# A change to a kernel

A Trainium2 kernel in raw Bass. Each change is traced through the code before it is run; then its result is given, and at the end why.

## The inputs

From the reference program:

~~~python
D_MODEL = 1024
BATCH = 1
SEQ = 512
DEPTH = 2
DEC_BATCH = 1
DEC_SEQ = 32
PAST_LEN = 256
CHUNK = 64
Q_BLOCK = 128
N_HEADS = 8
HEAD_DIM = 64
V_DIM = 2 * HEAD_DIM
ATTN_QK = N_HEADS * HEAD_DIM
ATTN_V = N_HEADS * V_DIM
D_LRU = D_MODEL
LRU_BLOCKS = 16
LRU_BW = D_LRU // LRU_BLOCKS
CONV_W = 4
LRU_C = 8.0
D_FF = 4 * D_MODEL
EPS = 1e-6
NEG = -1e30
IN_SIZES = (ATTN_QK, ATTN_QK, ATTN_QK, ATTN_QK, ATTN_V, D_LRU, D_LRU, D_MODEL, D_MODEL)
D_IN = 4 * ATTN_QK + ATTN_V + 2 * D_LRU + 2 * D_MODEL
kernel_name = "hybrid_diffattn_rglru_streaming_step"
_drawn_inputs = setup_inputs
def setup_inputs(seed: int = 0) -> dict:
    key = jax.random.key(seed)
    ks = jax.random.split(key, 32)
    f32 = jnp.float32
    nrm = lambda k, s, sc: jax.random.normal(k, s, f32) * sc
    gain = lambda k, s: 1.0 + 0.05 * jax.random.normal(k, s, f32)
    u = jax.random.uniform(ks[20], (DEPTH, D_LRU), f32, 0.9, 0.999)
    a_base = u ** (1.0 / LRU_C)
    lru_lambda = jnp.log(a_base) - jnp.log1p(-a_base)
    return {
        'x_prompt': nrm(ks[0], (BATCH, SEQ, D_MODEL), 1.0),
        'x_sample': nrm(ks[1], (DEC_BATCH, DEC_SEQ, D_MODEL), 1.0),
        'cache_k': nrm(ks[2], (DEPTH, DEC_BATCH, PAST_LEN, 2 * N_HEADS, HEAD_DIM), 1.0),
        'cache_v': nrm(ks[3], (DEPTH, DEC_BATCH, PAST_LEN, N_HEADS, V_DIM), 1.0),
        'state_conv': nrm(ks[4], (DEPTH, DEC_BATCH, CONV_W - 1, D_LRU), 1.0),
        'state_lru': nrm(ks[5], (DEPTH, DEC_BATCH, D_LRU), 0.5),
        'w_in': nrm(ks[6], (DEPTH, D_MODEL, D_IN), D_MODEL ** -0.5),
        'lambda_q1': nrm(ks[7], (DEPTH, HEAD_DIM), 0.1),
        'lambda_k1': nrm(ks[8], (DEPTH, HEAD_DIM), 0.1),
        'lambda_q2': nrm(ks[9], (DEPTH, HEAD_DIM), 0.1),
        'lambda_k2': nrm(ks[10], (DEPTH, HEAD_DIM), 0.1),
        'g_sub': gain(ks[11], (DEPTH, V_DIM)),
        'conv_w': nrm(ks[12], (DEPTH, CONV_W, D_LRU), CONV_W ** -0.5),
        'conv_b': nrm(ks[13], (DEPTH, D_LRU), 0.01),
        'w_rg': nrm(ks[14], (DEPTH, LRU_BLOCKS, LRU_BW, LRU_BW), LRU_BW ** -0.5),
        'b_rg': nrm(ks[15], (DEPTH, D_LRU), 0.01),
        'w_ig': nrm(ks[16], (DEPTH, LRU_BLOCKS, LRU_BW, LRU_BW), LRU_BW ** -0.5),
        'b_ig': nrm(ks[17], (DEPTH, D_LRU), 0.01),
        'lru_lambda': lru_lambda,
        'w_branch_attn': nrm(ks[18], (DEPTH, ATTN_V, D_MODEL), ATTN_V ** -0.5),
        'w_branch_lru': nrm(ks[19], (DEPTH, D_LRU, D_MODEL), D_LRU ** -0.5),
        'w_out': nrm(ks[21], (DEPTH, D_MODEL, D_MODEL), D_MODEL ** -0.5),
        'w_up': nrm(ks[22], (DEPTH, D_MODEL, D_FF), D_MODEL ** -0.5),
        'w_down': nrm(ks[23], (DEPTH, D_FF, D_MODEL), D_FF ** -0.5),
        'g_mix_pre': gain(ks[24], (DEPTH, D_MODEL)),
        'g_mix_post': gain(ks[25], (DEPTH, D_MODEL)),
        'g_mlp_pre': gain(ks[26], (DEPTH, D_MODEL)),
        'g_mlp_post': gain(ks[27], (DEPTH, D_MODEL)),
    }
def setup_inputs(seed=0):
    import zlib
    import numpy as np
    out = dict(_drawn_inputs(seed))
    spreads = {}
    factors = {'lambda_q2': 3.328, 'b_rg': 29.665, 'b_ig': 8.0}
    for name, (base, spread) in spreads.items():
        noise = np.random.default_rng([zlib.crc32(name.encode()), seed]).standard_normal(out[name].shape)
        drawn = base * np.exp(spread * noise) if base else spread * noise
        out[name] = __import__('jax').numpy.asarray(drawn.astype(out[name].dtype))
    for name, factor in factors.items():
        out[name] = (out[name] * factor).astype(out[name].dtype)
    return out
~~~

## The kernel

This version passes the check below. Parts that the changes do not touch are left out, as marked.

~~~python
import math
from contextlib import ExitStack
import concourse.bass as bass
from concourse import mybir
P = 128
ALU = mybir.AluOpType
ACT = mybir.ActivationFunctionType
F32 = mybir.dt.float32
F32R = mybir.dt.float32r
EPS = 1e-6
NHEAD = 8
HD = 64
# ... lines 13 to 15 left out
KT = 8
NS = 32
NP_ = 512
NT = NS + NP_
HT = NT // 2
# ... lines 21 to 26 left out
WR = 4
TL = 144
T_GB, T_WA, T_WL, T_WO, T_MLP = 48, 56, 64, 72, 80
# ... lines 30 to 39 left out
def need(eng, sem, value, first=False):
    if first or isinstance(value, int) and value <= 0:
# ... lines 42 to 57 stand in the diff
        base = (nc.sbuf_base + 31) // 32 * 32
        arena = {}
        def at(name, shape, dt, offset):
# ... lines 61 to 63 left out
            assert offset + size <= nc.sbuf_usable_end, (name, offset + size)
            arena[name] = (offset, size)
            return nc.alloc_sbuf_tensor_at(name, shape, dt, offset=offset)
        top = [base]
        def room(nbytes):
            o = top[0]
            top[0] += (nbytes + 31) // 32 * 32
            assert top[0] <= nc.sbuf_usable_end, top[0] - nc.sbuf_usable_end
# ... lines 72 to 77 left out
        def sem(name):
            return ctx.enter_context(nc.semaphore(name))
        TILE = NT * 4
        X = sb("X", [P, KT, NT])
        W_RAW_AT = room(WR * KT * P * 4)
        w_raw = at("w_raw", [P, WR, KT, P], F32, W_RAW_AT)
        w_lo = at("w_lo", [P, WR, KT, P], F32R, W_RAW_AT)
        W_HI_AT = room(2 * KT * P * 4)
        S_AT = room(14592)
        w_hi = at("w_hi", [P, 5, KT, P], F32R, W_HI_AT)
# ... lines 88 to 161 left out
        PJ = ctx.enter_context(nc.psum_tensor("PJ", [P, 2, 2, 512], F32))
        PX = ctx.enter_context(nc.psum_tensor("PX", [P, 4, 512], F32))
        w_landed = [sem(f"w_landed{i}") for i in range(WR + 1)]
        w_hi_ready, w_lo_ready, tile_done, evacuated = map(sem, ("w_hi_ready", "w_lo_ready", "tile_done", "evacuated"))
# ... lines 166 to 202 left out
        def out_bank(grp, half):
            if grp in (1, 2):
                return PX[:, 2, :] if (grp, half) == (1, 0) else PJ[:, 1, 0, :] if (grp, half) == (1, 1) else PX[:, 3 * half, :]
# ... lines 206 to 211 stand in the diff
            return first_lo if n.slot == WR else w_lo[:, n.slot, :, :]
        def mixer_tile(l, first, r, j):
            return TileNo(TL * l + first + 4 * r + j, j, deep=True, apart=2 * l + 1)
        def pair_tile(l, p, i):
            n = TL * l + 12 * p + i
# ... lines 217 to 223 stand in the diff
            if i < 2:
                return TileNo(TL * l + T_GB + i, i, apart=2 * l + 1)
            return TileNo(TL * l + T_GB + i, i % WR, deep=True, apart=2 * l + 1)
        def out_tile(l, i):
# ... lines 228 to 235 stand in the diff
        def x_count(S):
            return 10 * (S - 1)
# ... lines 238 to 267 left out
            return GA[:, 2 * p:2 * p + 2, :].rearrange("p a b -> p (a b)")[:, 0:4 * 256].rearrange("p (g c) -> p g c", g=4)
# ... lines 269 to 275 stand in the diff
            return PX[:, b, :] if g == 4 else PX[:, 2 + b, :] if g == 3 else PJ[:, g - 1, b, :]
# ... lines 277 to 283 left out
                          A[name].rearrange("l o d -> (l o) d") if name == "state_lru" else A[name]).then_inc(landed, 16)
# ... lines 285 to 290 stand in the diff
            return A["w_down"].rearrange("l (c h k p) (m n) -> l c h m p k n", c=2, h=2, p=P, n=P)[l, c, half, m]
        block = ctx.enter_context(nc.Block())
        @block.sync
        def _(sp):
            def load_x(g):
                if g == 0:
# ... lines 297 to 314 stand in the diff
                for first, name, block in ((T_GB, "w_in", 48), (T_WA, "w_branch_attn", 0), (T_WL, "w_branch_lru", 0), (T_WO, "w_out", 0)):
                    with sp.Fori(0, KT // WR) as r:
                        for j in range(WR):
# ... lines 318 to 328 stand in the diff
                            load(mlp_tile(l, c, 4 * r, j), columns("w_up", l, 16 * c + 4 * r + j))
                    with sp.Fori(0, 4) as r:
                        for j in range(WR):
                            load(mlp_tile(l, c, 16 + 4 * r, j), down_source(l, c, j % 2, 2 * r + j // 2))
            for g in range(3):
                load_x(g)
            for i in range(WR + 1):
                load_apart(pair_tile(0, 0, i), pair_source(0, 0, i))
# ... lines 337 to 339 left out
            for l in range(DEPTH):
                load_layer(l)
# ... lines 342 to 350 stand in the diff
                to = out["y_sample"][0] if g == 0 else out["y_prompt"][0, P * (g - 1):P * g, :]
                sp.dma_start(to, y_out[0:NS if g == 0 else P, g, :, :].rearrange("p a b -> p (a b)")).then_inc(out_stored, 16)
            sp.wait_ge(out_stored, 16 * 5)
        @block.gpsimd
        def _(pool):
            pool.memset(ident[:], 0.0).then_inc(const_step, 1)
            pool.wait_ge(const_step, 1)
            pool.affine_select(out=ident[:], in_=ident[:], compare_op=ALU.not_equal, fill=1.0, base=0,
                               pattern=[[-1, P]], channel_multiplier=1).then_inc(ident_ready, 1)
            pool.iota(bias_p[:, 1, :], [[-1, NP_]], base=NP_ - P, channel_multiplier=1,
                      allow_small_or_imprecise_dtypes=True).then_inc(const_step, 1)
            pool.iota(bias_s[:, 1, :], [[-1, NKS]], base=PAST, channel_multiplier=1,
# ... lines 363 to 460 left out
        def _(pe):
# ... lines 462 to 468 left out
            def gemm(n, src, k0, buf, free, first=True, end=True, ks=range(KT), waits=None):
                if ks[0] == 0:
                    tile_in(n)
                    need(pe, evacuated, free)
                for k in ks:
                    if waits is not None:
                        pe.wait_ge(waits[0], waits[1] + k)
                    w = (w_hi[:, n.hi, k, :], low(n)[:, k, :])
                    for a, b in ((0, 0), (0, 1), (1, 0)):
                        for half in range(2):
                            mm = pe.matmul(PJ[:, buf, half, 0:HT], w[a], src[b][:, k0 + k, HT * half:HT * half + HT],
                                           start=first and k == 0 and a + b == 0, stop=end and k == KT - 1 and a == 1)
                if ks[-1] == KT - 1:
                    mm.then_inc(tile_done, 1)
            H = (h_hi, h_lo)
            def half_gemm(n, src, k0, o, h, ks, first=True, end=True):
                for k in ks:
                    w = (w_hi[:, n.hi, k, :], low(n)[:, k, :])
                    for a, b in ((0, 0), (0, 1), (1, 0)):
                        mm = pe.matmul(o, w[a], src[b][:, k0 + k, HC[h]], start=first and k == 0 and a + b == 0, stop=end and k == KT - 1 and a == 1)
                return mm
            def half_sum(bank, src, start=True, stop=True):
                return pe.matmul(PX[:, bank, 0:src.shape[-1]], ones[:], src, start=start, stop=stop)
            def x_sums(l, h, ks):
                for k in ks:
                    pe.wait_ge(xsq_ready, 10 * l + 5 * h + (1, 2, 3, 3, 4, 4, 5, 5)[k])
                    mm = half_sum(h, Y[:, k, HC[h]], k == 0, k == KT - 1)
                if ks[-1] == KT - 1:
                    mm.then_inc(x_ssq, 1)
# ... lines 498 to 517 left out
            def trio(S, tiles):
                l = S // 2
                n, n1, n2 = tiles
                for h in range(2):
                    for k in range(KT):
# ... lines 523 to 527 left out
                        mm = half_gemm(n, H, 0, trio_bank(0, h), h, (k,))
                        if h == 1 and k == KT - 1:
                            mm.then_inc(tile_done, 1)
                        if k == 0 and S > 0:
                            if h == 0:
                                tile_in(n1)
# ... lines 534 to 536 left out
                        elif k == 0 and h == 0:
                            tile_in(n1)
# ... lines 539 to 551 stand in the diff
                        if S == 0 and h == 0 and k in (0, 2):
                            turn_x(3 + k // 2)
# ... lines 554 to 559 left out
                        if h == 1 and S % 2 == 0 and k < 4:
                            x_sums(l, 0, (2 * k, 2 * k + 1))
# ... lines 562 to 573 stand in the diff
                for half in range(2):
                    mm = pe.matmul(PX[:, bank + half, 0:HT], ones[:], src[:, HT * half:HT * half + HT], start=True, stop=True)
                return mm
            def gates(l, p, u):
# ... lines 578 to 580 left out
                need(pe, lru_act, 5 * g2, first=p + u == 0)
# ... lines 582 to 590 left out
            def turn_k(l, p, m):
                g = 4 * l + p
                n = TileNo(TL * l, 0) + 12 * p + 2 + m
                pe.wait_ge(evacuated, n.value + 1)
                need(pe, k_staged, 2 * g + m, first=p + m == 0)
# ... lines 596 to 601 left out
            def turn_past(l, p):
                g = 4 * l + p
                pe.wait_ge(past_landed, 48 * (g + 1))
                need(pe, pt_lo_ready, NU * g, first=p == 0)
                for m in range(2):
                    for a in range(2):
                        mm = pe.transpose(PX[:, 2, 256 * m + P * a:256 * m + P * a + P], pk_raw[:, a, m, :], ident[:])
# ... lines 609 to 617 stand in the diff
                        pe.wait_ge(evacuated, n.value - (3 if p == 0 else 1))
                    if grp == 0:
                        pe.wait_ge(evacuated, n.value)
                    at_ = PJ[:, 1, 0, 0:256] if grp == 0 else PJ[:, 0, (grp - 1) // 2, 256 * ((grp - 1) % 2):][:, 0:256]
                    o = at_.rearrange("p (u c) -> p u c", u=2)
                    for k in range(KT):
                        w = (his[:, :, k, :], los[:, :, k, :])
                        for a, b in ((0, 0), (0, 1), (1, 0)):
                            mm = pe.matmul(o, H[a][:, k, cols(grp)], w[b], start=k == 0 and a + b == 0, stop=k == KT - 1 and a == 1)
                    if grp in (2, 4):
                        mm.then_inc(v_bank_done, 1)
                    if grp == 0:
                        mm.then_inc(tile_done, 2)
# ... lines 631 to 675 left out
            def weigh_v(l, p, t):
# ... lines 677 to 683 left out
                need(pe, o_placed, NU * g + t, first=p + t == 0)
# ... lines 685 to 687 left out
                for i, u in enumerate(heads):
                    for kt in kts:
                        o = turned_block(t, i, kt)
                        for a, b in ((0, 0), (0, 1), (1, 0)):
                            if qs > 0:
                                v, pt = V[a][:, 1 + kt, u, :], PT[b][:, o]
                            elif kt < 2:
# ... lines 695 to 697 left out
                            mm = pe.matmul(PX[:, 3, w * i:w * i + w], v, pt, start=kt == 0 and a + b == 0, stop=kt == kts[-1] and a == 1)
                mm.then_inc(pv_done, 1)
# ... lines 700 to 706 stand in the diff
                    n = mlp_tile(l, c, 16 + 4 * r, j)
                    half, fresh = j % 2, first and j < 2
                    gemm(n, (u_hi, u_lo), 8 * half, j // 2, (n.value - 1 if fresh else n.value - 2) if half == 0 else 0,
                         first=half == 0, end=half == 1,
                         waits=(u_lo_ready, 16 * (2 * l + c) + 8 * half + 1) if fresh else None)
            def down_end(l):
                U_ = (u_hi, u_lo)
                for half in range(2):
                    n = mlp_tile(l, 1, 28, half)
                    gemm(n, U_, 8 * half, 0, n.value - 2 if half == 0 else 0, first=half == 0, end=half == 1)
                n, n1 = mlp_tile(l, 1, 28, 2), mlp_tile(l, 1, 28, 3)
                tile_in(n)
                pe.wait_ge(evacuated, n.value - 2)
                half_gemm(n, U_, 0, trio_bank(1, 0), 0, range(KT), end=False)
                tile_in(n1)
                half_gemm(n1, U_, 8, trio_bank(1, 0), 0, range(KT), first=False).then_inc(half_done, 1)
                half_gemm(n, U_, 0, trio_bank(1, 1), 1, range(0, 6), end=False)
                y_half_sum(l, 1, 0)
                half_gemm(n, U_, 0, trio_bank(1, 1), 1, range(6, 8), end=False).then_inc(tile_done, 1)
                half_gemm(n1, U_, 8, trio_bank(1, 1), 1, range(KT), first=False).then_inc(tile_done, 1)
# ... lines 727 to 735 left out
            for l in range(DEPTH):
                for p in range(4):
                    g = 4 * l + p
                    n, n1, n2, n3 = (pair_tile(l, p, i) for i in range(4))
# ... lines 740 to 799 left out
                for first, src, ready in ((T_WA, (o_hi, o_lo), o_lo_ready), (T_WL, (l_hi, l_lo), l_lo_ready)):
                    with pe.Fori(0, KT // 4) as r:
                        for j in range(4):
                            n = mixer_tile(l, first, r, j)
                            gemm(n, src, 0, j % 2, n.value - 1, waits=(ready, 8 * l + 1) if j == 0 else None)
                M = (m_hi, m_lo)
                for i in range(6):
                    n = out_tile(l, i)
                    gemm(n, M, 0, i % 2, n.value - 1, waits=(m_lo_ready, 8 * l + 1) if i == 0 else None)
                n, n1 = out_tile(l, 6), out_tile(l, 7)
                tile_in(n)
                pe.wait_ge(evacuated, n.value - 1)
                half_gemm(n, M, 0, trio_bank(0, 0), 0, range(KT)).then_inc(half_done, 1)
                tile_in(n1)
                pe.wait_ge(evacuated, n.value)
                half_gemm(n1, M, 0, trio_bank(1, 0), 0, range(KT)).then_inc(half_done, 1)
                half_gemm(n, M, 0, trio_bank(0, 1), 1, range(0, 4))
                y_half_sum(l, 0, 0)
                half_gemm(n, M, 0, trio_bank(0, 1), 1, range(4, 8)).then_inc(tile_done, 1)
                half_gemm(n1, M, 0, trio_bank(1, 1), 1, range(KT)).then_inc(tile_done, 1)
                trio(2 * l + 1, [mlp_tile(l, 0, 0, j) for j in range(3)])
                fourth(2 * l + 1, mlp_tile(l, 0, 0, 3))
# ... lines 822 to 828 stand in the diff
                        ones_sum(acc_x).then_inc(x_ssq, 1)
                    down_four(l, c, 0)
                    with pe.Fori(1, 4 if c == 0 else 3) as r:
# ... lines 832 to 849 left out
        def _(act):
            def split_hi(n, first=False):
                act.wait_ge(w_landed[n.slot], n.landed())
                need(act, tile_done, n.held, first=first)
                act.activation(w_hi[:, n.hi, :, :], raw(n), ACT.Copy).then_inc(w_hi_ready, 1)
# ... lines 855 to 889 left out
            def mix_out(l, i, h=None):
# ... lines 891 to 893 left out
                else:
                    act.wait_ge(tile_done, n.value + 1)
# ... lines 896 to 907 left out
            def f_square(l, m, h=None):
                t = m if h is None else m + h
                act.wait_ge(f_scaled, 9 * l + t + 1)
                c = slice(0, NT) if h is None else HC[h]
                if t == 0:
                    need(act, y_ssq, 4 * l + 2)
# ... lines 914 to 918 left out
            def renew(l, s):
# ... lines 920 to 926 left out
                    mix_out(l, 7, 1)
# ... lines 928 to 934 stand in the diff
                if s == 1:
                    for c in range(5):
                        x_chunk_square(0, c)
                split_hi(mlp_tile(l, 0, 0, 3) if s == 0 else pair_tile(l + 1, 0, 3))
# ... lines 939 to 944 left out
                split_hi(mlp_tile(l, 0, 4, 0) if s == 0 else pair_tile(l + 1, 0, 4))
                if s == 1:
                    x_rs_half(l + 1, 1)
            def qk_split(l, p, i):
                g = 4 * l + p
                act.wait_ge(evacuated, TL * l + 12 * p + i + 1)
# ... lines 951 to 991 left out
            def gelu(l, p, u):
                act.wait_ge(evacuated, TL * l + 12 * p + 8 + u + 1)
                act.wait_ge(v_stored, 32 * (4 * l + p + 1))
                act.activation(L[:, 2 * p + u, :], T[:, u, :], ACT.Gelu_apprx_tanh).then_inc(gelu_done, 1)
            def gate_a(l, p, u):
                act.wait_ge(evacuated, TL * l + 12 * p + 10 + u + 1)
                act.activation(GA[:, 2 * p + u, :], T[:, u, :], ACT.Tanh, scale=0.5).then_inc(ga_done, 1)
            def conv_start(l, p, u):
                g2 = 2 * (4 * l + p) + u
                f = 2 * p + u
                act.wait_ge(evacuated, TL * l + 12 * p + 6 + u + 1)
# ... lines 1003 to 1021 left out
            def sub_square(l, p, u):
                g2 = 2 * (4 * l + p) + u
                act.wait_ge(o_placed, NU * (4 * l + p + 1))
                need(act, o_ssq, g2, first=p + u == 0)
                act.activation(sq_o[:], O[:, 2 * p + u, :], ACT.Square).then_inc(o_squared, 1)
            def sub_log(l, p, u):
                g2 = 2 * (4 * l + p) + u
                act.wait_ge(o_ssq, g2 + 1)
                need(act, o_normed, g2, first=p + u == 0)
                act.activation(halves(rr(p)), PX[:, 2:4, 0:HT], ACT.Ln, scale=1.0 / VD, bias=eps_col[:, 0:1]).then_inc(o_rs, 1)
            def sub_exp(l, p, u):
                g2 = 2 * (4 * l + p) + u
# ... lines 1034 to 1040 stand in the diff
                        split_hi(n + 2)
                    elif j == 2:
                        split_hi(mlp_tile(l, 0, 4, 1))
                    act.wait_ge(evacuated, n.value + 1)
                    act.activation(T[:, j % 2, :], T[:, j % 2, :], ACT.Square).then_inc(relu2_done, 1)
                    act.wait_ge(relu2_done, 16 * (2 * l + c) + i + 1)
                    if not isinstance(r, int):
                        own_wait(act)
                    act.activation(u_hi[:, i, :], T[:, j % 2, :], ACT.Copy).then_inc(u_hi_ready, 1)
                    if first:
                        for k in ((), (0, 1, 2), (3, 4, 5), (6, 7))[j]:
                            x_square(l, k)
            def down_four(l, c, r):
                for m in range(2):
                    for half in range(2):
                        split_hi(mlp_tile(l, c, 16 + 4 * r, 2 * m + half) + 2)
                    if c == 1:
                        f_square(l, 2 * r + m)
            def down_end(l):
                split_hi(mlp_tile(l, 1, 28, 2))
                split_hi(mlp_tile(l, 1, 28, 3))
                load_table(ACT.Ln)
                if l < DEPTH - 1:
                    split_hi(pair_tile(l + 1, 0, 0))
# ... lines 1065 to 1070 stand in the diff
                act.activation(X[:, 0:4, cols(g)], x_bank(g, 0).rearrange("p (k c) -> p k c", k=4), ACT.Copy).then_inc(x_in_act, 1)
            act.dma_start(gain_row[:], A["g_mix_pre"][0].rearrange("(k p) -> k p", p=P)).then_inc(gain_landed, 16)
# ... lines 1073 to 1078 left out
            split_hi(pair_tile(0, 0, 0))
            h_chunk(0, 0, 0)
            h_chunk(0, 0, 1)
            split_hi(pair_tile(0, 0, 1))
# ... lines 1083 to 1108 left out
            for l in range(DEPTH):
# ... lines 1110 to 1194 left out
                with act.Fori(0, KT // 4) as r:
                    for j in range(4):
                        n, i = mixer_tile(l, T_WA, r, j), 4 * r + j
                        split_hi(n + 2)
                        if j == 0:
                            act.wait_ge(tile_done, TL * l + T_WA)
# ... lines 1201 to 1203 left out
                with act.Fori(0, KT // 4) as r:
                    for j in range(4):
                        n, i = mixer_tile(l, T_WL, r, j), 4 * r + j
                        split_hi(n + 2)
# ... lines 1208 to 1211 left out
                for i in range(6):
                    if i < 5:
                        split_hi(out_tile(l, i + 2))
                    mix_out(l, i)
                    if i == 4:
                        split_hi(out_tile(l, 7))
# ... lines 1218 to 1228 stand in the diff
                        act.wait_ge(x_ssq, 3 * l + 3)
                        act.activation(halves(r2q[:]), PX[:, 0:2, 0:HT], ACT.Ln, scale=1.0 / (KT * P), bias=eps_col[:, 0:1]).then_inc(x_rs, 1)
                        act.wait_ge(x_rs, 6 * l + 5)
                        act.activation(r2q[:], r2q[:], ACT.Exp, scale=-1.0).then_inc(x_rs, 1)
                        with act.Fori(1, 4) as r:
# ... lines 1234 to 1252 left out
        def _(dve):
            def split_lo(n):
                dve.wait_ge(w_hi_ready, n.value + 1)
                dve.tensor_tensor(low(n)[:], raw(n), w_hi[:, n.hi, :, :].bitcast(F32), ALU.subtract).then_inc(w_lo_ready, 1)
# ... lines 1257 to 1284 left out
            def renew(l, s):
# ... lines 1286 to 1294 left out
                y_sum(l, s, 9 - s, HC[1])
# ... lines 1296 to 1302 stand in the diff
                x_chunk(l, s, 1, 0)
# ... lines 1304 to 1307 left out
                split_lo(mlp_tile(l, 0, 0, 3) if s == 0 else pair_tile(l + 1, 0, 3))
# ... lines 1309 to 1314 left out
            def first_two_out(S):
                l = S // 2
                n = mlp_tile(l, 0, 0, 0) if S % 2 else pair_tile(l, 0, 0)
# ... lines 1318 to 1330 left out
                for j in range(2):
                    dve.wait_ge(tile_done, n.value + j + 1)
                    if S % 2:
                        dve.tensor_scalar(T[:, j, HC[1]], trio_bank(j, 1), 0.0, None, ALU.max).then_inc(evacuated, 1)
                    else:
                        dve.tensor_tensor(T[:, j, HC[1]], trio_bank(j, 1), rs[:, HC[1]], ALU.mult).then_inc(evacuated, 1)
            def f_last(l, h):
# ... lines 1338 to 1340 left out
                else:
                    dve.wait_ge(tile_done, n.value + 1)
# ... lines 1343 to 1350 left out
            def times_rs(dst, n):
                dve.wait_ge(tile_done, n.value + 1)
                dve.tensor_tensor(halves(dst), proj(n), halves(rs[:]), ALU.mult).then_inc(evacuated, 1)
            def qk_tile(l, p, i):
# ... lines 1355 to 1362 left out
                else:
                    dve.wait_ge(tile_done, n.value + 1)
                    dve.tensor_tensor(T[:, i % 2, HC[0]], trio_bank(2 if i == 2 else 1, 0), rs[:, HC[0]], ALU.mult)
                    dve.tensor_tensor(T[:, i % 2, HC[1]], trio_bank(2 if i == 2 else 1, 1), rs[:, HC[1]], ALU.mult).then_inc(evacuated, 1)
            def v_rows(l, p, bank):
# ... lines 1368 to 1373 left out
                else:
                    dve.wait_ge(tile_done, TL * l + 12 * p + 6)
# ... lines 1376 to 1386 left out
            def u_tile(l, p, u):
# ... lines 1388 to 1393 left out
                dve.wait_ge(tile_done, n.value + 1)
                dve.tensor_tensor(U[:, u, 3:3 + NS], PJ[:, n.slot % 2, 0, 0:NS], rs[:, 0:NS], ALU.mult)
                dve.tensor_tensor(U[:, u, 38:38 + HT - NS], PJ[:, n.slot % 2, 0, NS:HT], rs[:, NS:HT], ALU.mult)
                dve.tensor_tensor(U[:, u, 38 + HT - NS:38 + NP_], PJ[:, n.slot % 2, 1, 0:HT], rs[:, HT:NT], ALU.mult).then_inc(evacuated, 1)
# ... lines 1398 to 1496 left out
            def sub_norm(l, p, u):
                g2 = 2 * (4 * l + p) + u
                f = 2 * p + u
# ... lines 1500 to 1506 stand in the diff
                        split_lo(n + 2)
                    if not (first and j < 2):
                        dve.wait_ge(u_lo_ready, 16 * (2 * l + c) + 4 * r + j - 1)
                        dve.wait_ge(tile_done, n.value + 1)
                        if first:
                            dve.tensor_scalar(T[:, j % 2, HC[0]], trio_bank(2 if j == 2 else 1, 0), 0.0, None, ALU.max)
                            dve.tensor_scalar(T[:, j % 2, HC[1]], trio_bank(2 if j == 2 else 1, 1), 0.0, None, ALU.max).then_inc(evacuated, 1)
                        else:
                            dve.tensor_scalar(halves(T[:, j % 2, :]), proj(n), 0.0, None, ALU.max).then_inc(evacuated, 1)
                    if first and j == 2:
                        split_lo(mlp_tile(l, 0, 4, 1))
                    if first:
                        for k in ((), (1,), (2, 3, 4), (5, 6, 7))[j]:
                            x_sum(l, k)
            def f_tile(l, m):
                n = mlp_tile(l, 1, 16 + 2 * m - 2 * (m % 2), 2 * (m % 2))
                dve.wait_ge(tile_done, n.value + 2)
                for half in range(2):
                    cl = slice(HT * half, HT * half + HT)
                    dve.tensor_tensor(Y[:, m, cl], Y[:, m, cl], PJ[:, m % 2, half, 0:HT], ALU.add).then_inc(evacuated, 1)
# ... lines 1527 to 1530 left out
            def down_four(l, c, r):
                for j in range(2):
# ... lines 1533 to 1535 left out
                    if c == 0:
                        dve.wait_ge(tile_done, n.value + 2)
                        for half in range(2):
                            cl = slice(HT * half, HT * half + HT)
                            if not isinstance(r, int) and half == 0:
                                own_wait(dve)
                            dve.tensor_copy(Y[:, m, cl], PJ[:, j, half, 0:HT]).then_inc(evacuated, 1)
# ... lines 1543 to 1546 left out
            def down_end(l):
                for half in range(2, 4):
                    split_lo(mlp_tile(l, 1, 28, half))
                if l < DEPTH - 1:
                    split_lo(pair_tile(l + 1, 0, 0))
                f_tile(l, 6)
# ... lines 1553 to 1558 stand in the diff
            dve.memset(ones[:], 1.0)
            dve.memset(eps_col[:], EPS)
# ... lines 1561 to 1648 left out
            for l in range(DEPTH):
# ... lines 1650 to 1732 left out
                with dve.Fori(0, KT // 4) as r:
                    for j in range(4):
# ... lines 1735 to 1738 left out
                        dve.wait_ge(tile_done, n.value + 1)
# ... lines 1740 to 1742 left out
                with dve.Fori(0, KT // 4) as r:
                    for j in range(4):
                        n, i = mixer_tile(l, T_WL, r, j), 4 * r + j
                        split_lo(n + 2)
                        dve.wait_ge(tile_done, n.value + 1)
# ... lines 1748 to 1752 left out
                for i in range(6):
                    if i < 5:
                        split_lo(out_tile(l, i + 2))
                    if i > 1:
                        y_sum(l, 0, i - 1)
                    if i == 4:
                        split_lo(out_tile(l, 7))
                        split_lo(mlp_tile(l, 0, 0, 0))
# ... lines 1761 to 1771 stand in the diff
                        with dve.Fori(1, 4) as r:
# ... lines 1773 to 1813 left out
~~~

## The check

Each version is built for the chip and then run in the instruction-level simulator with its race detector on. The run must end, and the outputs must be finite and agree with the reference within bounds. A version can fail by a data race, a semaphore race, a deadlock, NaN or inf, wrong values, a read of memory that it has not written, or a refusal by the build. The simulator fills memory that was never written with NaN and refuses most reads of bytes that still belong to an earlier tile.

## Change 1, to the kernel above

~~~diff
--- before.py
+++ after.py
@@ -42,16 +42,18 @@
         return
     eng.wait_ge(sem, value)
 class TileNo:
-    def __init__(self, value, slot, hi=None, held=None, deep=False, apart=0):
+    def __init__(self, value, slot, hi=None, held=None, deep=False, apart=0, turn=None, home=None):
         self.value, self.slot, self.deep, self.apart = value, slot, deep, apart
+        self.turn = value if turn is None else turn
+        self.home = slot % WR if home is None else home
         self.hi = (slot if deep else slot % 2) if hi is None else hi
         self.held = (0 if deep else value - 1) if held is None else held
     def __add__(self, k):
-        return TileNo(self.value + k, (self.slot + k) % WR if self.slot < WR else k % WR, deep=self.deep, apart=self.apart)
+        return TileNo(self.value + k, (self.home + k) % WR, deep=self.deep, apart=self.apart)
     def landed(self):
         if self.slot == WR:
             return 16 * (self.apart + 1)
-        return 4 * (self.value - self.slot) + (16 - 16 * self.apart if self.slot == 0 else 16)
+        return 4 * (self.turn - self.slot) + (16 - 16 * self.apart if self.slot == 0 else 16)
 def hybrid_encoder(nc, A, out):
     DEPTH = A["w_in"].shape[0]
     with ExitStack() as ctx:
@@ -206,6 +208,8 @@
             if grp == 3:
                 return PX[:, 1, :] if half == 0 else PJ[:, 1, 1, :]
             return PJ[:, 0, half, :]
+        LEAD_SLOT = (WR, 1, 0, 2, 3)
+        LEAD_TURN = (0, 1, 4, 2, 3)
         def raw(n):
             return first_raw[:] if n.slot == WR else w_raw[:, n.slot, :, :]
         def low(n):
@@ -217,7 +221,10 @@
             if p == 0 and i == 0:
                 return TileNo(n, WR, WR, 0, apart=2 * l)
             if p == 0 and i < 5:
-                return TileNo(n, i % WR, i % WR, 0, apart=2 * l + 1)
+                slot = LEAD_SLOT[i]
+                return TileNo(n, slot, (4, 1, 0, 3, 2)[i], TL * l if i == 3 else 0, apart=2 * l + 1, turn=LEAD_TURN[i] + TL * l, home=i % WR)
+            if p == 0 and i == 5:
+                return TileNo(n, 1, 0, n - 2, apart=2 * l + 1)
             hi = 2 if i == 5 else (i + p + (i > 5)) % 2
             return TileNo(n, i % WR, hi, n - (2 if i in (5, 6, 7) else 1), apart=2 * l + 1)
         def gate_b_tile(l, i):
@@ -228,8 +235,11 @@
             return TileNo(TL * l + T_WO + i, i % WR, deep=True, apart=2 * l + 1)
         def mlp_tile(l, c, later, j):
             n = TL * l + (T_MLP + 32 * c) + later + j
-            if isinstance(n, int) and n == TL * l + T_MLP:
+            i = n - TL * l - T_MLP if isinstance(n, int) else WR + 1
+            if i == 0:
                 return TileNo(n, WR, WR, 0, deep=True, apart=2 * l + 1)
+            if i < WR + 1:
+                return TileNo(n, LEAD_SLOT[i], deep=True, apart=2 * l + 2, turn=LEAD_TURN[i] + TL * l + T_MLP, home=i % WR)
             return TileNo(n, j, deep=True, apart=2 * l + 2)
         def trio_bank(j, h):
             return PJ[:, j, h, 0:HW[h]] if j < 2 else PX[:, 2 + h, 0:HW[h]]
@@ -269,7 +279,7 @@
         def v_sample_at(p):
             return L[0:NS, 2 * p + 1, 0:256]
         def proj(n):
-            return PJ[:, n.slot % 2, :, 0:HT]
+            return PJ[:, n.home % 2, :, 0:HT]
         def pre_gain(S, k):
             return first_gain[:, k:k + 1] if S == 0 else gain(S // 2, k, R_MPRE if S % 2 else R_GPRE)
         def x_bank(g, b):
@@ -285,6 +295,8 @@
         def columns(name, l, block):
             return A[name].rearrange("l (k p) (b n) -> l b p k n", p=P, n=P)[l, block]
         def pair_source(l, p, j):
+            if isinstance(p, int) and p == 0 and j in (4, 5):
+                j = 9 - j
             return columns("w_in", l, 4 * j + p if j < 4 else 16 + 8 * ((j - 4) // 2) + 2 * p + j % 2)
         o_turns = [(0,), (1, 2), (3,), (), (4,), (5, 6), (), (7,)]
         def down_source(l, c, half, m):
@@ -297,18 +309,18 @@
                     sp.dma_start(x_in[0:NS, 0, :], A["x_sample"][0]).then_inc(x_landed[0], 16)
                 else:
                     sp.dma_start(x_in[:, g, :], A["x_prompt"][0, P * (g - 1):P * g, :]).then_inc(x_landed[g], 16)
-            def load(n, source):
-                sp.wait_ge(tile_done, n.value - WR + 1)
+            def load(n, source, behind=0):
+                sp.wait_ge(tile_done, n.value - WR + 1 + behind)
                 sp.dma_start(raw(n), source).then_inc(w_landed[n.slot], 16)
-            def load_early(n, source):
-                need(sp, tile_done, n.value - 2 * WR + 1)
+            def load_behind(n, base, source):
+                sp.wait_ge(tile_done, base - WR + n.slot + 1)
                 sp.dma_start(raw(n), source).then_inc(w_landed[n.slot], 16)
             def load_apart(n, source):
                 sp.dma_start(raw(n), source).then_inc(w_landed[n.slot], 16)
             def load_layer(l):
                 def pair(p, first=0):
                     for j in range(first, 12):
-                        load(TileNo(TL * l + 12 * p + j, j % WR), pair_source(l, p, j))
+                        load(TileNo(TL * l + 12 * p + j, j % WR), pair_source(l, p, j), int(first > 0 and j in (6, 7)))
                 pair(0, WR + 1)
                 with sp.Fori(1, 4) as p:
                     pair(p)
@@ -318,11 +330,10 @@
                             load(TileNo(TL * l + first + WR * r + j, j), columns(name, l, block + WR * r + j))
                 sp.wait_ge(lru_step, 12 * 8 * (l + 1))
                 load_apart(mlp_tile(l, 0, 0, 0), columns("w_up", l, 0))
-                load_early(mlp_tile(l, 0, 4, 0), columns("w_up", l, 4))
+                for j in (2, 1, 3, 4):
+                    load_behind(mlp_tile(l, 0, 0, j), TL * l + T_MLP, columns("w_up", l, j))
                 for j in range(1, WR):
-                    load(mlp_tile(l, 0, 0, j), columns("w_up", l, j))
-                for j in range(1, WR):
-                    load(mlp_tile(l, 0, 4, j), columns("w_up", l, 4 + j))
+                    load(mlp_tile(l, 0, 4, j), columns("w_up", l, 4 + j), int(j > 1))
                 for c in range(2):
                     with sp.Fori(0 if c else 2, 4) as r:
                         for j in range(WR):
@@ -342,9 +353,8 @@
                 if l < DEPTH - 1:
                     sp.wait_ge(x_ssq, 3 * l + 3)
                     load_apart(pair_tile(l + 1, 0, 0), pair_source(l + 1, 0, 0))
-                    load_early(pair_tile(l + 1, 0, WR), pair_source(l + 1, 0, WR))
-                    for i in range(1, WR):
-                        load(pair_tile(l + 1, 0, i), pair_source(l + 1, 0, i))
+                    for i in (2, 1, 3, 4):
+                        load_behind(pair_tile(l + 1, 0, i), TL * (l + 1), pair_source(l + 1, 0, i))
             for g in range(5):
                 sp.wait_ge(out_placed, 2 * g + 2 if g < 3 else g + 4)
                 need(sp, out_placed_dve, g - 2)
@@ -539,13 +549,19 @@
                         mm = half_gemm(n1, H, 0, trio_bank(1, h), h, (k,))
                         if k == KT - 1:
                             mm.then_inc(tile_done if h == 1 else half_trio, 1)
-                        if h == 0 and k == 4:
+                        lead = 4 if S == 0 else 1
+                        if h == 0 and k == lead:
                             tile_in(n2)
                             if S == 0:
                                 pe.wait_ge(x_in_act, 3)
                                 pe.wait_ge(x_in_dve, 4)
-                        later = range(2 * k - 8, 2 * k - 6) if h == 0 else (k,)
-                        if h == 1 or k >= 4:
+                        if h == 1:
+                            later = (k,)
+                        elif S == 0:
+                            later = range(2 * k - 8, 2 * k - 6)
+                        else:
+                            later = (k - 1,) if k < KT - 1 else (k - 1, k)
+                        if h == 1 or k >= lead:
                             mm = half_gemm(n2, H, 0, trio_bank(2, h), h, later)
                         if h == 1 and k == KT - 1:
                             mm.then_inc(tile_done, 1)
@@ -562,12 +578,11 @@
                         if h == 1 and S % 2 == 0 and k >= 5:
                             x_sums(l, 1, (2 * k - 10, 2 * k - 9))
             def fourth(S, n):
+                if S % 2 == 0:
+                    x_sums(S // 2, 1, (6, 7))
                 tile_in(n)
                 pe.wait_ge(first_halves_out, S + 1)
-                half_gemm(n, H, 0, trio_bank(1, 0), 0, range(0, 4))
-                if S % 2 == 0:
-                    x_sums(S // 2, 1, (6, 7))
-                half_gemm(n, H, 0, trio_bank(1, 0), 0, range(4, 8))
+                half_gemm(n, H, 0, trio_bank(1, 0), 0, range(KT))
                 pe.wait_ge(evacuated, n.value - 1)
                 half_gemm(n, H, 0, trio_bank(1, 1), 1, range(KT)).then_inc(tile_done, 1)
             def ones_sum(src, bank=0):
@@ -609,9 +624,12 @@
                 mm.then_inc(past_turned, 1)
             def v_groups(l, p, grps):
                 n, n1 = pair_tile(l, p, 4), pair_tile(l, p, 5)
-                assert n.hi == 0 or n.hi == 1
-                his = w_hi[:, n.hi:3:2 - n.hi, :, :]
-                los = w_lo[:, n.slot:n.slot + 2, :, :]
+                if p == 0:
+                    assert (n1.hi, n.hi, n1.slot, n.slot) == (0, 2, 1, 3)
+                    his, los = w_hi[:, 0:3:2, :, :], w_lo[:, 1:4:2, :, :]
+                else:
+                    assert n.hi in (0, 1) and (n1.hi, n.slot, n1.slot) == (2, 0, 1)
+                    his, los = w_hi[:, n.hi:3:2 - n.hi, :, :], w_lo[:, 0:2, :, :]
                 for grp in grps:
                     if grp == 1:
                         tile_in(n1)
@@ -700,7 +718,7 @@
             def up_four(l, c, r):
                 for j in range(4):
                     n = mlp_tile(l, c, 4 * r, j)
-                    gemm(n, H, 0, j % 2, n.value - 2 if isinstance(r, int) and j == 0 else n.value - 1)
+                    gemm(n, H, 0, j % 2, n.value - 2 if isinstance(r, int) and r == 0 and j == 0 else n.value - 1)
             def down_four(l, c, r):
                 first = isinstance(r, int)
                 for j in range(4):
@@ -822,7 +840,9 @@
                 for c in range(2):
                     if c == 1:
                         up_four(l, c, 0)
-                    with pe.Fori(1, 4) as r:
+                    if c == 0:
+                        up_four(l, c, 1)
+                    with pe.Fori(1 if c else 2, 4) as r:
                         up_four(l, c, r)
                     if c == 0:
                         pe.wait_ge(x_summed, 7 * l + 7)
@@ -928,7 +948,6 @@
                 else:
                     f_square(l, 7, 1)
                 h_chunk(S, 0, 2)
-                split_hi(mlp_tile(l, 0, 0, 2) if s == 0 else pair_tile(l + 1, 0, 2))
                 y_rs_half(l, s, 1)
                 h_chunk(S, 0, 3)
                 h_chunk(S, 0, 4)
@@ -1034,7 +1053,7 @@
                 act.wait_ge(o_rs, 2 * g2 + 1)
                 act.activation(rr(p), rr(p), ACT.Exp, scale=-0.5).then_inc(o_rs, 1)
             def up_four(l, c, r):
-                first = isinstance(r, int) and c == 0
+                first = isinstance(r, int) and r == 0 and c == 0
                 for j in range(4):
                     n, i = mlp_tile(l, c, 4 * r, j), 4 * r + j
                     if not first:
@@ -1065,6 +1084,7 @@
                 f_square(l, 6)
                 if l < DEPTH - 1:
                     split_hi(pair_tile(l + 1, 0, 1))
+                    split_hi(pair_tile(l + 1, 0, 2))
                 f_square(l, 7, 0)
             def place_x(g):
                 act.wait_ge(x_turned, 2 * g)
@@ -1218,11 +1238,14 @@
                         split_hi(mlp_tile(l, 0, 0, 0))
                 mix_out(l, 6, 0)
                 split_hi(mlp_tile(l, 0, 0, 1))
+                split_hi(mlp_tile(l, 0, 0, 2))
                 mix_out(l, 7, 0)
                 renew(l, 0)
                 for c in range(2):
                     up_four(l, c, 0)
-                    with act.Fori(1, 4) as r:
+                    if c == 0:
+                        up_four(l, c, 1)
+                    with act.Fori(1 if c else 2, 4) as r:
                         up_four(l, c, r)
                     if c == 0:
                         down_four(l, c, 0)
@@ -1296,7 +1319,6 @@
                 h_rest(S, 0, 1)
                 x_chunk(l, s, 0, 3)
                 h_rest(S, 0, 2)
-                split_lo(mlp_tile(l, 0, 0, 2) if s == 0 else pair_tile(l + 1, 0, 2))
                 x_chunk(l, s, 0, 4)
                 h_rest(S, 0, 3)
                 h_rest(S, 0, 4)
@@ -1500,7 +1522,7 @@
                 dve.wait_ge(o_rs, 2 * g2 + 2)
                 dve.scalar_tensor_tensor(out=O[:, f, :], in0=O[:, f, :], scalar=gs[:, l:l + 1], in1=rr(p), op0=ALU.mult, op1=ALU.mult).then_inc(o_normed, 1)
             def up_four(l, c, r):
-                first = isinstance(r, int) and c == 0
+                first = isinstance(r, int) and r == 0 and c == 0
                 for j in range(4):
                     n = mlp_tile(l, c, 4 * r, j)
                     if not first:
@@ -1553,6 +1575,7 @@
                 y_sum(l, 1, 5)
                 if l < DEPTH - 1:
                     split_lo(pair_tile(l + 1, 0, 1))
+                    split_lo(pair_tile(l + 1, 0, 2))
                 y_sum(l, 1, 6)
                 f_last(l, 0)
                 y_sum(l, 1, 7, HC[0])
@@ -1761,11 +1784,14 @@
                 y_sum(l, 0, 5)
                 y_sum(l, 0, 6, HC[0])
                 split_lo(mlp_tile(l, 0, 0, 1))
+                split_lo(mlp_tile(l, 0, 0, 2))
                 y_sum(l, 0, 7, HC[0])
                 renew(l, 0)
                 for c in range(2):
                     up_four(l, c, 0)
-                    with dve.Fori(1, 4) as r:
+                    if c == 0:
+                        up_four(l, c, 1)
+                    with dve.Fori(1 if c else 2, 4) as r:
                         up_four(l, c, r)
                     down_four(l, c, 0)
                     if c == 0:
~~~

### Trace

1. The diff, in order.
- `TileNo`: new `turn` (used by `landed`) and `home` (used by `__add__`, `proj`).
- `LEAD_SLOT`/`LEAD_TURN`: slot, turn and `hi` set anew for pair tiles 1 to 4 of p=0 and mlp tiles 1 to 4, and `hi` 0 for pair tile 5 of p=0; touches `w_raw`/`w_lo`, `w_hi`, `w_landed`.
- `pair_source`: blocks 4 and 5 swap for p=0.
- SP: `load` gains `behind`; `load_behind` replaces `load_early`; new load order 2, 1, 3, 4.
- `trio`: n2 starts at k=1 for S>0 (PX bank 2). `fourth`: `x_sums` moves to the front.
- `v_groups`: new slices for p=0.
- `up_four(l, 0, 1)` is unrolled on PE, ACT and DVE.
- ACT and DVE: the split of tile 2 moves before `renew`.

2. Landing counts, pair, l=0. Tile 1: slot 1, turn 1, 4*0+16=16. Tile 2: slot 0, turn 4, 16+16-16=16. Tile 3: slot 2, turn 2, 16. Tile 4: slot 3, turn 3, 16. Each is its slot's first landing. Tile 5: slot 1, 4*4+16=32; tile 8: slot 0, 32+0=32; both second landings. For l=1, tile 2 gives 4*148+16-48=560. Layer 0 has 36 multiples of 4 below 144, less values 0 and 80, so 34 landings; the 35th is 560. The counts agree.

3. Mlp counts. Tile 2: slot 0, turn 84 at l=0, apart 2: 336+16-32=320. Slot 0 earlier received turns 4 to 76, which is 19; the 20th landing is 320. Tile 4: slot 3, turn 83: 4*80+16=336, the 21st landing after turns 3 to 79 (20). Tiles 1 and 3 give 336 likewise. Agreed.

4. Does a load overwrite a slot still being read? `load_behind` waits for base-3+slot. For mlp base 80: slots 0, 1, 2, 3 wait for 77, 78, 79, 80, which are exactly the completions of out tiles 76, 77, 78, 79 in those slots. For the next pair, base 144: 141 to 144, freeing 140 to 143. Order 2, 1, 3, 4 makes the waits rise. Pair tile 5 replaces tile 1, waits for 2. Tile 6 (slot 2) replaces tile 3: 6-3+1=4. Tile 7 (slot 3) replaces tile 4: 5. Tile 8 (slot 0) replaces tile 2: 5. Mlp tiles 5, 6, 7 wait for relative 2, 4, 5, freeing tiles 1, 3, 4. Closed.

5. Does a split overwrite a live `w_hi` slot? Pair: tile 1 hi 1, tile 2 hi 0, tile 3 hi 3, tile 4 hi 2, tile 5 hi 0, tile 6 hi 1, tile 7 hi 0. Before layer 1, mlp tiles 140 to 143 hold hi 0 to 3. Tile 1 lands only after 142, tile 2 after 141, tile 4 after 144, so their hi slots are free. Tile 3 lands after 143 yet takes hi 3, held by 143; its `held` of `TL * l` = 144 covers this. Tile 5 waits for relative 3, freeing tile 2's hi 0. Tile 7 waits for relative 5; the producer is the single `then_inc(tile_done, 2)`, going 4 to 6, so both v tiles are done. Deep mlp tiles have hi equal to slot, so the landing covers them.

6. Could the extra `behind` deadlock SP? Tile 6's load waits for 4 and its split already waited for n-2=4; tile 7's load waits for 5, and its split too. Mlp tile 7 needs relative 5: ACT splits it at j=1 of `up_four(l, 0, 1)`, after waiting at j=0 for tile 4's evacuation. DVE likewise has already evacuated tile 4. No cycle.

7. V operands. Tile 4 now holds block 5 and tile 5 block 4, through `pair_source` in both the early loads and `pair(0, WR + 1)`; the loop's p from 1 is no Python int and is not swapped. `w_hi[:, 0:3:2]` gives hi 0 (tile 5) then hi 2 (tile 4); `w_lo[:, 1:4:2]` gives slot 1 (tile 5) then slot 3 (tile 4). Head u=0 gets block 4, as required. Strides are along the free dimension, legal by the Trainium skill's SBUF page, which reserves only dim 0 for partitions.

8. `proj` banks. Mlp tile 4 has slot 3 but home 0; PE writes `j % 2`=0 and `proj` reads 0. Tile 4+2: `(0+2)%4` = slot 2, value 86, right for tile 6; tile 6+2 gives slot 0, tile 8. `u_tile` still uses `n.slot % 2`, with tiles 6 and 7 on unchanged slots.

9. The unrolled trip. PE's `free` for r=1, j=0 is n.value-1, as the loop had. ACT and DVE get `first` false because of `r == 0`, so splits run 6, 7, 8, 9, following 5 from r=0, and DVE uses `proj`. ACT loses `own_wait` for r=1: is the copy into `u_hi` then unordered behind the Square? `act.wait_ge(relu2_done, 16 * (2 * l + c) + i + 1)` stands between them. Chunks 4 to 7 are distinct from those of r=0. Remaining loops start at 2 for c=0, so no trip repeats.

10. `trio`, S>0. n2's h=0 chunks: k=1 does 0, k=6 does 5, k=7 does 6 and 7; all eight, start at 0 and stop at 7. Each uses an H chunk no later than the one n has just used. Tile 2 must be split: ACT and DVE do it before `renew`, and loading needs only 77 (or 141), already behind the PE work then waited on. The w_hi_ready order 0, 1, 2, 3, 4 is kept.

11. Is PX bank 2 free at k=1 rather than 4? Earlier uses by attention are behind the whole output projection. The y half sums' bank is in left-out lines. A half 0 sum is read before its row factor can produce the H chunk that PE has waited on. Only a half 1 sum in bank 2 would be exposed, because `y_rs_half(l, s, 1)` runs after `h_chunk(S, 0, 2)`; the printed lines do not show this. Half 1 of n2 uses bank 3, behind half 1 chunks of H.

12. `fourth`: `x_sums(…, 1, (6, 7))` now precedes `tile_in(n)`. No PE increment stood between the old and new places, so nothing ACT needs has moved behind it. Its bank PX 1 is not PJ 1; the first/last flags of the chain are unchanged.

13. Weighing: no fault on the printed lines. The riskiest access is pair tile 3's split into hi 3 while tile 143 may be reading it; `held` 144 closes it. The residual doubt is the early PX bank 2 write. The forecast is a pass.

Verdict before the run: it passes the check (chance of passing: 82 in 100).

### Result

The version passed the check. It also gave the right result on a Trainium2 chip.

## Why change 1 passed

A near version failed with a data race:

~~~text
RaceCondition: Single-core race (core 0)
WRITE(w_raw_50) without proper synchronization with prior op READ(w_lo_51) which is PE instruction #210, but this WRITE is only synchronized with PE instructions through #205. The current op is SDMA packets on HWDGE queue of SP (qSPDynamicHW) engines 0,1,2,3,4,5,6,7,8,9,10,11,12,13,14,15 (#11 on engine 0).
Prior Instruction I-2250 :  PE Matmult out=[dt.float32@PJ_set+1024:[[2048, 128], [1, 288]]] in=[dt.float32r@h_hi_73_set:[[4352, 128], [1, 288]], dt.float32r@w_lo_51_set+2048:[[4096, 128], [1, 128]]] start_tensor_calc=False stop_tensor_calc=False tile_size=(128, 128) tile_position=(0, 0) 
[cut]
~~~

From that version to this one (the hunks that bear on the fault; 11 others are left out):

~~~diff
--- before.py
+++ after.py
@@ -309,6 +310,6 @@
                 else:
                     sp.dma_start(x_in[:, g, :], A["x_prompt"][0, P * (g - 1):P * g, :]).then_inc(x_landed[g], 16)
-            def load(n, source):
-                sp.wait_ge(tile_done, n.value - WR + 1)
+            def load(n, source, behind=0):
+                sp.wait_ge(tile_done, n.value - WR + 1 + behind)
                 sp.dma_start(raw(n), source).then_inc(w_landed[n.slot], 16)
             def load_behind(n, base, source):
@@ -320,5 +321,5 @@
                 def pair(p, first=0):
                     for j in range(first, 12):
-                        load(TileNo(TL * l + 12 * p + j, j % WR), pair_source(l, p, j))
+                        load(TileNo(TL * l + 12 * p + j, j % WR), pair_source(l, p, j), int(first > 0 and j in (6, 7)))
                 pair(0, WR + 1)
                 with sp.Fori(1, 4) as p:
@@ -333,5 +334,5 @@
                     load_behind(mlp_tile(l, 0, 0, j), TL * l + T_MLP, columns("w_up", l, j))
                 for j in range(1, WR):
-                    load(mlp_tile(l, 0, 4, j), columns("w_up", l, 4 + j))
+                    load(mlp_tile(l, 0, 4, j), columns("w_up", l, 4 + j), int(j > 1))
                 for c in range(2):
                     with sp.Fori(0 if c else 2, 4) as r:
~~~

The easiest place to break is the refill of a slot whose lead tile no longer has the tile number that the slot suggests. `LEAD_SLOT = (WR, 1, 0, 2, 3)` puts tile 3 in slot 2 and tile 4 in slot 3, while SP's wait `n.value - WR + 1` assumes that tile n-4 was the last tenant. For pair tile 6 that is 3, proving only tiles 0 to 2 finished; slot 2 is still read by tile 3. `int(first > 0 and j in (6, 7))` raises the waits to 4 and 5, and `int(j > 1)` does the same for mlp tiles 6 and 7.

The near version lacks both. Its message fits: `w_lo_51_set+2048` is slot 2 (1024 elements a slot), k=0, and `PJ_set+1024` with 288 columns is `trio_bank(1, 0)`, so the read is likely tile 3 in `fourth`. The SP write is likely tile 6's load in layer 0.

The deciding rule comes from the code and the message: `tile_done` must have counted the slot's last reader before the DMA overwrites it.

In the version that passed, `home` and the unrolled `up_four(l, c, 1)` keep mlp tile 4 on slot 3 and bank 0; a loop's non-int `n` would give it slot 0. The printed hunks do not show whether the near version has these lines.

The trace in hindsight. Step 4 decided it: "Tile 6 (slot 2) replaces tile 3: 6-3+1=4. Tile 7 (slot 3) replaces tile 4: 5." The absence of the first of these waits is what the near version's message reports; the second was missing there too, but no race on slot 3 is shown. Step 6 showed that the two waits add no cycle. Step 11 rested on left-out lines for the half-sum bank; the result settles in the simulator that the earlier write to PX bank 2 meets no race there, and the chip run gave the right result. Step 13 named tile 3's `w_hi` split as the riskiest access; the near version's run points to the refill of slot 2, already closed in step 4.

To carry over. When a change permutes which tile sits in which ring slot, recompute for every later load the last reader of that slot and compare it with the count the load waits for, instead of trusting a formula that assumes tile n minus ring size.
